# Mixer and FFN phase: release accounting for the transposed-activation uses of the two-deep PSUM pair ring

A Trainium2 kernel in raw Bass, reviewed for correctness before it was run.

## The reference

~~~python
import jax, jax.numpy as jnp
from jax import lax
import numpy as np
D_MODEL = 1024
BATCH = 1
SEQ = 2048
DEPTH = 1
ATT_HEADS = 8
ATT_KV_HEADS = 2
HEAD_DIM = 64
ATT_WIDTH = ATT_HEADS * HEAD_DIM
KV_WIDTH = ATT_KV_HEADS * HEAD_DIM
IDX_HEADS = 8
IDX_DIM = 64
TOPK_MAX = 256
Q_BLOCK = 128
ROPE_THETA = 500000.0
ROPE_FRACTION = 4
HG_HEADS = 4
HG_KDIM = 128
HG_VDIM = 128
HG_FWIDTH = HG_HEADS * HG_KDIM
HG_WIDTH = HG_HEADS * HG_VDIM
CHUNK = 64
MIX_WIDTH = ATT_WIDTH + HG_WIDTH
D_FF = ((-(-8 * D_MODEL // 3) + 255) // 256) * 256
NORM_EPS = 1e-6
IN_SPLITS = (ATT_WIDTH, KV_WIDTH, KV_WIDTH, IDX_HEADS * IDX_DIM, IDX_DIM, IDX_HEADS,
             HG_FWIDTH, HG_FWIDTH, HG_WIDTH, HG_WIDTH)
IN_WIDTH = sum(IN_SPLITS)
kernel_name = "hymba_dsa_hgrn2_sandwich_layer"
def rms_norm(x, gain):
    x32 = x.astype(jnp.float32)
    y = x32 * lax.rsqrt(jnp.mean(x32 * x32, axis=-1, keepdims=True) + NORM_EPS)
    return (y * gain.astype(jnp.float32)).astype(x.dtype)
def partial_rope(x, pos):
    d = x.shape[-1]
    rd = d // ROPE_FRACTION
    half = rd // 2
    inv = ROPE_THETA ** (-jnp.arange(half, dtype=jnp.float32) / half)
    ang = pos.astype(jnp.float32)[:, None] * inv[None, :]
    ang = ang.reshape((ang.shape[0],) + (1,) * (x.ndim - 3) + (half,))
    cos = jnp.cos(ang).astype(x.dtype)
    sin = jnp.sin(ang).astype(x.dtype)
    x1 = x[..., :half]
    x2 = x[..., half:rd]
    return jnp.concatenate([x1 * cos - x2 * sin, x2 * cos + x1 * sin, x[..., rd:]], axis=-1)
def split_columns(p):
    pts = []
    acc = 0
    for s in IN_SPLITS[:-1]:
        acc += s
        pts.append(acc)
    return jnp.split(p, pts, axis=-1)
def dsa_attention(q, k, v, qi, ki, wi):
    B, T = q.shape[0], q.shape[1]
    S = k.shape[1]
    topk = min(TOPK_MAX, S // 4)
    nb = T // Q_BLOCK
    key_pos = jnp.arange(S)
    group = ATT_HEADS // ATT_KV_HEADS
    def to_blocks(a):
        return jnp.swapaxes(a.reshape((B, nb, Q_BLOCK) + a.shape[2:]), 0, 1)
    qpos = jnp.arange(T).reshape(nb, Q_BLOCK)
    def block(args):
        qb, qib, wib, tpos = args
        rel = jax.nn.relu(jnp.einsum('bthd,bsd->btsh', qib, ki))
        iscore = jnp.einsum('btsh,bth->bts', rel, wib).astype(jnp.float32)
        causal = key_pos[None, :] <= tpos[:, None]
        iscore = jnp.where(causal[None], iscore, -jnp.inf)
        _, idx = lax.top_k(iscore, topk)
        valid = idx <= tpos[None, :, None]
        ksel = jax.vmap(lambda kk, ii: kk[ii])(k, idx)
        vsel = jax.vmap(lambda vv, ii: vv[ii])(v, idx)
        qg = qb.reshape(B, Q_BLOCK, ATT_KV_HEADS, group, HEAD_DIM)
        s = jnp.einsum('btgrd,btkgd->btgrk', qg, ksel).astype(jnp.float32) * (HEAD_DIM ** -0.5)
        s = jnp.where(valid[:, :, None, None, :], s, -jnp.inf)
        p = jax.nn.softmax(s, axis=-1).astype(v.dtype)
        o = jnp.einsum('btgrk,btkgd->btgrd', p, vsel)
        return o.reshape(B, Q_BLOCK, ATT_WIDTH)
    out = lax.map(block, (to_blocks(q), to_blocks(qi), to_blocks(wi), qpos))
    return jnp.swapaxes(out, 0, 1).reshape(B, T, ATT_WIDTH)
def hgrn2_chunkwise(q, k, v, logf):
    B, T, H, K = q.shape
    V = v.shape[-1]
    nc = T // CHUNK
    def chunks(a):
        return jnp.moveaxis(a.reshape(B, nc, CHUNK, H, a.shape[-1]), 1, 0)
    tri = jnp.tril(jnp.ones((CHUNK, CHUNK), dtype=bool))
    def step(state, inp):
        qc, kc, vc, gc = inp
        b = jnp.cumsum(gc, axis=1)
        o_inter = jnp.einsum('bthk,bhkv->bthv', qc * jnp.exp(b), state)
        diff = b[:, :, None] - b[:, None, :]
        decay = jnp.exp(jnp.where(tri[None, :, :, None, None], diff, -jnp.inf))
        a = jnp.einsum('bthk,bshk,btshk->bhts', qc, kc, decay)
        o_intra = jnp.einsum('bhts,bshv->bthv', a, vc)
        b_last = b[:, -1]
        new_state = jnp.exp(b_last)[..., None] * state + jnp.einsum(
            'bshk,bshv->bhkv', kc * jnp.exp(b_last[:, None] - b), vc)
        return new_state, o_inter + o_intra
    s0 = jnp.zeros((B, H, K, V), jnp.float32)
    _, o = lax.scan(step, s0, (chunks(q), chunks(k), chunks(v), chunks(logf)))
    return jnp.moveaxis(o, 0, 1).reshape(B, T, H, V)
def hgrn2_mixer(hq, hf, hi, hg, lb_param, out_gain, layer):
    B, T = hq.shape[0], hq.shape[1]
    lb = jnp.cumsum(jax.nn.softmax(lb_param.astype(jnp.float32), axis=0), axis=0)[layer]
    f = lb + (1.0 - lb) * jax.nn.sigmoid(hf.astype(jnp.float32))
    logf = jnp.log(f).reshape(B, T, HG_HEADS, HG_KDIM)
    k = (1.0 - f).reshape(B, T, HG_HEADS, HG_KDIM)
    q = jax.nn.silu(hq.astype(jnp.float32)).reshape(B, T, HG_HEADS, HG_KDIM)
    v = hi.astype(jnp.float32).reshape(B, T, HG_HEADS, HG_VDIM)
    o = hgrn2_chunkwise(q, k, v, logf)
    o = rms_norm(o, out_gain.reshape(HG_HEADS, HG_VDIM))
    o = o.reshape(B, T, HG_WIDTH) * jax.nn.silu(hg.astype(jnp.float32))
    return o.astype(hq.dtype)
def setup_inputs(seed: int = 0) -> dict:
    key = jax.random.key(seed)
    ks = jax.random.split(key, 13)
    f32 = jnp.float32
    def w(k, shape, fan_in):
        return jax.random.normal(k, shape, f32) * (fan_in ** -0.5)
    def gain(k, shape):
        return 1.0 + 0.02 * jax.random.normal(k, shape, f32)
    return {
        "x": jax.random.normal(ks[0], (BATCH, SEQ, D_MODEL), f32),
        "norm_pre_mix": gain(ks[1], (DEPTH, D_MODEL)),
        "w_in": w(ks[2], (DEPTH, D_MODEL, IN_WIDTH), D_MODEL),
        "w_out": w(ks[3], (DEPTH, MIX_WIDTH, D_MODEL), MIX_WIDTH),
        "norm_post_mix": gain(ks[4], (DEPTH, D_MODEL)),
        "hg_lower_bound": jax.random.normal(ks[5], (DEPTH + 1, HG_FWIDTH), f32),
        "hg_out_norm": gain(ks[6], (DEPTH, HG_WIDTH)),
        "norm_pre_ffn": gain(ks[7], (DEPTH, D_MODEL)),
        "w_gate": w(ks[8], (DEPTH, D_MODEL, D_FF), D_MODEL),
        "w_up": w(ks[9], (DEPTH, D_MODEL, D_FF), D_MODEL),
        "w_down": w(ks[10], (DEPTH, D_FF, D_MODEL), D_FF),
        "norm_post_ffn": gain(ks[11], (DEPTH, D_MODEL)),
    }
def reference(x, norm_pre_mix, w_in, w_out, norm_post_mix, hg_lower_bound, hg_out_norm,
              norm_pre_ffn, w_gate, w_up, w_down, norm_post_ffn):
    B, T, _ = x.shape
    pos = jnp.arange(T)
    idx_scale = (IDX_HEADS ** -0.5) * (IDX_DIM ** -0.5)
    for l in range(DEPTH):
        h = rms_norm(x, norm_pre_mix[l])
        proj = jnp.einsum('btd,de->bte', h, w_in[l])
        q, k, v, qi, ki, wi, hq, hf, hi, hg = split_columns(proj)
        q = partial_rope(q.reshape(B, T, ATT_HEADS, HEAD_DIM), pos)
        k = partial_rope(k.reshape(B, T, ATT_KV_HEADS, HEAD_DIM), pos)
        v = v.reshape(B, T, ATT_KV_HEADS, HEAD_DIM)
        qi = partial_rope(qi.reshape(B, T, IDX_HEADS, IDX_DIM), pos)
        ki = partial_rope(ki, pos)
        wi = wi * idx_scale
        att_out = dsa_attention(q, k, v, qi, ki, wi)
        hg_out = hgrn2_mixer(hq, hf, hi, hg, hg_lower_bound, hg_out_norm[l], l)
        mix = jnp.einsum('bte,ed->btd', jnp.concatenate([att_out, hg_out], axis=-1), w_out[l])
        x = x + rms_norm(mix, norm_post_mix[l])
        h2 = rms_norm(x, norm_pre_ffn[l])
        ff = jax.nn.silu(jnp.einsum('btd,df->btf', h2, w_gate[l])) * jnp.einsum('btd,df->btf', h2, w_up[l])
        ff = jnp.einsum('btf,fd->btd', ff, w_down[l])
        x = x + rms_norm(ff, norm_post_ffn[l])
    return x
_drawn_inputs = setup_inputs
def setup_inputs(seed=0):
    import zlib
    import numpy as np
    out = dict(_drawn_inputs(seed))
    spreads = {}
    factors = {'norm_post_mix': 3.496,
     'hg_out_norm': 3.459,
     'norm_pre_ffn': 3.443,
     'norm_post_ffn': 4.894}
    for name, (base, spread) in spreads.items():
        noise = np.random.default_rng([zlib.crc32(name.encode()), seed]).standard_normal(out[name].shape)
        drawn = base * np.exp(spread * noise) if base else spread * noise
        out[name] = __import__('jax').numpy.asarray(drawn.astype(out[name].dtype))
    for name, factor in factors.items():
        out[name] = (out[name] * factor).astype(out[name].dtype)
    return out
~~~

## The kernel before

This version deadlocked:

~~~text
DeadlockException: Deadlock detected!
simulate(): machine quiescent with 29 timeline(s) still parked — deadlock:
  core 0 I-10039: parked on SemWait { wait: SyncWait { sync_type: semaphore, id: 161, ant_name: Some("m_left_ready"), wait_mode: sem_ge_imm, wait_value: Some(4), wait_reg: None }, receive_overhead_ns: 35 }
  core 0 I-10041: parked on DeviceAcquire { device: Engine { engine: Pool, component: WAIT_STAGE }, role: OTHER, parts: DeviceParts { mask: 65535, mode: 0 } }
  core 0 I-10042: parked on DeviceAcquire { device: Engine { engine: Pool, component: WAIT_STAGE }, role: OTHER, parts: DeviceParts { mask: 65535, mode: 0 } }
  core 0 I-10043: parked on DeviceAcquire { device: Engine { engine: Pool, component: WAIT_STAGE }, role: OTHER, parts: DeviceParts { mask: 65535, mode: 0 } }
  core 0 I-10044: parked on DeviceAcquire { device: Engine { engine: Pool, component: WAIT_STAGE }, role: OTHER, parts: DeviceParts { mask: 65535, mode: 0 } }
  core 0 I-10046: parked on DeviceAcquire { device: Engine { engine: Pool, component: WAIT_STAGE }, role: OTHER, parts: DeviceParts { mask: 65535, mode: 0 } }
  core 0 I-10047: parked on DeviceAcquire { device: Engine { engine: Pool, component: WAIT_STAGE }, role: OTHER, parts: DeviceParts { mask: 65535, mode: 0 } }
  core 0 I-10049: parked on DeviceAcquire { device: Engine { engine: Pool, component: WAIT_STAGE }, role: OTHER, parts: DeviceParts { mask: 65535, mode: 0 } }
[cut]
~~~

Parts that the change does not touch are left out, as marked.

~~~python
from contextlib import ExitStack
import numpy as np
import concourse.bass as bass
from concourse import mybir
F32 = mybir.dt.float32
F32R = mybir.dt.float32r
BF16 = mybir.dt.bfloat16
ALU = mybir.AluOpType
ACT = mybir.ActivationFunctionType
AX_X = mybir.AxisListType.X
P = 128
T, D = 2048, 1024
NB = T // P
KD = D // P
HEADS, KV, HD = 8, 2, 64
GROUP = HEADS // KV
ATT = HEADS * HD
IH = 8
TOPK = 256
HG, HK = 4, 128
FF = 2816
NF = FF // P
EPS = 1e-6
ROPE = 8
THETA = 500000.0
SPLITS = (512, 128, 128, 512, 64, 8, 512, 512, 512, 512)
Q0, K0, V0, QI0, KI0, WI0, HQ0, HF0, HI0, HG0 = [sum(SPLITS[:n]) for n in range(10)]
IN_W = sum(SPLITS)
CHUNKS = [(HQ0 + 342 * n, 342) for n in range(5)] + [(HQ0 + 1710, 338)] + [(338 * n, 338) for n in range(4)]
NC_IN = len(CHUNKS)
NH_IN = 6
CW = 342
W_AT = [KD * sum(w for _, w in CHUNKS[:n]) for n in range(NC_IN)]
IDX_SCALE = (IH ** -0.5) * (HD ** -0.5)
SM_SCALE = HD ** -0.5
NEG = -1.0e30
TAKEN = -3.0e38
LEVELS = (64, 32, 16, 8, 4, 2, 1)
NM = len(LEVELS) + 1
SB = 512
NS = T // SB
TS = SB // P
# ... lines 43 to 62 left out
def project_hgrn_phase(nc, a, proj_d, mix_d):
    HG_COLS, AT_COLS = list(range(NH_IN)), list(range(NH_IN, NC_IN))
    PASSES = [(0, HG_COLS), (0, AT_COLS), (1, HG_COLS), (1, AT_COLS), (2, HG_COLS), (3, HG_COLS),
              (3, AT_COLS), (2, AT_COLS)]
    chunks = [(s, col) for s, cols in PASSES for col in cols]
    NPROD = 4 * len(chunks)
# ... lines 69 to 72 left out
    SLOTS = 9
# ... lines 74 to 78 left out
    for c in range(1, len(chunks)):
        if chunks[c][0] != chunks[c - 1][0]:
            for i, (load, norm) in enumerate(((-20, -11), (-18, -9), (-16, -7), (-4, -2))):
                e = len(tiles)
                tiles.append(4 * chunks[c][0] + i)
                turned_after[4 * c - 4 + i] = e
                normed_at[4 * c + norm] = e
                loaded_at.setdefault(4 * c + load, []).append(e)
                uses_tile[4 * c + i] = e
    NT = len(tiles)
    with ExitStack() as ctx:
        def sb(name, shape, dt=F32):
            return ctx.enter_context(nc.sbuf_tensor(name, shape, dt))
        def psum(name, shape):
            return ctx.enter_context(nc.psum_tensor(name, shape, F32))
        def sem(name):
            return ctx.enter_context(nc.semaphore("p_" + name))
# ... lines 96 to 138 left out
        SA = psum("SA_p", [P, 2, 1024])
        PJ = psum("PJ", [P, 3, 512])
        SD = psum("SD", [P, 512])
        first_in, w_in, const_in = sem("first_in"), sem("w_in"), sem("const_in")
        x_in = [sem(f"x_in{n}") for n in range(3)]
        row_in = [sem("row_in0"), sem("row_in1")]
        ss_ready, rstd_ready, xn_ready = sem("ss_ready"), sem("rstd_ready"), sem("xn_ready")
        h_hi_ready = sem("h_hi_ready")
        w_hi_ready, w_lo_ready = sem("w_hi_ready"), sem("w_lo_ready")
        tile_done, staged = sem("tile_done"), sem("staged")
        stored = [sem("stored0"), sem("stored1")]
        pool_step, dve_step = sem("pool_step"), sem("dve_step")
        bounds_step, sums_ready = sem("bounds_step"), sem("sums_ready")
        sa_full, sa_free_act, sa_free_dve = sem("sa_full"), sem("sa_free_act"), sem("sa_free_dve")
        sig_ready, logf_ready = sem("sig_ready"), sem("logf_ready")
        hq_ready, hk_ready, gg_ready = sem("hq_ready"), sem("hk_ready"), sem("gg_ready")
# ... lines 155 to 160 left out
        use, reader = {}, []
        def enter(key, who):
            use[key] = len(reader)
            reader.append(who)
        def enter_turns(first, end):
            for n in range(first, end):
                if n in turned_after:
                    enter(("xT", turned_after[n]), "dve")
        enter(("xT", 0), "dve")
        enter(("xT", 1), "dve")
        enter_turns(0, begin[0])
        for b in range(NB):
            ends = [begin[b]] + [slot_end(b, k) for k in range(SLOTS)]
            for k, what in enumerate((("hqk", "tail"), ("decay0",), ("decay1",), ("level0",), ("decay2",),
                                      ("level1",), ("decay3",), ("level2",), ("level3", "kv"))):
                for name in what:
                    enter((name, b), "act" if name in ("hqk", "tail") or name[:5] == "decay" else "dve")
                enter_turns(ends[k], ends[k + 1])
        def pair(key):
            return SA[:, use[key] % 2, :]
        def wait_pair_read(eng, n):
            done = reader[:n + 1].count(reader[n])
            eng.wait_ge(sa_free_act if reader[n] == "act" else sa_free_dve, done)
        def wait_pair_free(eng, key):
            if use[key] >= 2:
# ... lines 186 to 201 left out
        H_ROW = dict(q=0, f=512, i=1024, g=1536)
# ... lines 203 to 283 left out
        def _(act):
# ... lines 285 to 292 left out
            def split_hi(t):
                wait_pair_full(act, ("xT", t))
                s.activation(h_hi[:, :, t % 4 * P:(t % 4 + 1) * P], heads(pair(("xT", t)), KD), ACT.Copy)\
                 .then_inc(h_hi_ready, 1)
            def next_hi(c):
                act.wait_ge(w_in, 16 * (c + 1))
# ... lines 299 to 392 left out
        def _(dve):
            v = nc.vector
            link = linker(dve, dve_step)
            def normalise(t):
                dve.wait_ge(rstd_ready, t + 1)
                x = xt[:, t % 3, :]
                v.scalar_tensor_tensor(x, x, rstd[:, t % 4:t % 4 + 1], gain[:], ALU.mult, ALU.mult).then_inc(xn_ready, 1)
            def split_lo(t):
                dve.wait_ge(h_hi_ready, t + 1)
                to = slice(t % 4 * P, (t % 4 + 1) * P)
                v.tensor_tensor(h_lo[:, :, to], heads(pair(("xT", t)), KD), h_hi[:, :, to].bitcast(F32), ALU.subtract)\
                 .then_inc(sa_free_dve, 1)
            def w_low(c):
                dve.wait_ge(w_hi_ready, c + 1)
# ... lines 407 to 450 left out
            def levels(b, h):
# ... lines 452 to 455 left out
                v.tensor_tensor(am[:, h % 2], heads(pair((f"level{h}", b)), NM), pick[:], ALU.mult)\
                 .then_inc(sa_free_dve, 1)
                wait_pair_read(dve, use[f"level{h}", b])
                if n >= 2:
# ... lines 460 to 462 left out
            def new_state(b):
# ... lines 464 to 467 left out
                for h in range(HG):
                    last = v.scalar_tensor_tensor(state[:, (b + 1) % 2, h, :], state[:, b % 2, h, :], elast[:, h:h + 1],
                                                  heads(pair(("kv", b))[:, 0:512])[:, h, :], ALU.mult, ALU.add)
                last.then_inc(sa_free_dve, 1)
                wait_pair_read(dve, use["kv", b])
            def hgrn_half(b):
# ... lines 474 to 537 left out
        def _(pe):
            t = nc.tensor
            def turn(i):
                pe.wait_ge(xn_ready, i + 1)
                wait_pair_free(pe, ("xT", i))
                for k in range(KD):
# ... lines 544 to 646 left out
GROUPS = [(f, min(f + 4, NF)) for f in range(0, NF, 4)]
NG = len(GROUPS)
HID = 5
RING = 4
def mixer_phase(nc, a, proj_d, mix_d, x1_d, out):
    NK = lambda b: (b + 1) * P
    NCH = lambda b: -(-NK(b) // 512)
# ... lines 654 to 656 left out
    COUNTS = len(asked)
# ... lines 658 to 671 left out
    for x in items:
        if x[0] in ("out", "up", "down"):
            piece[x] = len(pieces)
            pieces.append(x)
    def read_by(x):
        return "act" if (x[0] == "out" and x[2] == 0) or (x[0] == "down" and x[2] == 0) else "dve"
# ... lines 678 to 689 left out
    for n, x in enumerate(items):
        if x in piece:
            for u in units_of(x):
                if u not in unit_no:
                    unit_no[u] = len(units)
                    units.append(u)
                    unit_first.append(n)
                    unit_last.append(n)
                unit_last[unit_no[u]] = n
    loads_after, splits_after = {}, {}
    for u in range(RING, len(units)):
        freed = unit_last[u - RING]
        loads_after.setdefault(freed, []).append(u)
        lag = 1 if items[freed][0] == "up" else 2 + (u % 2)
        splits_after.setdefault(max(freed, min(freed + lag, unit_first[u] - 1)), []).append(u)
    slots, weight = [], {}
    def slot(key, w):
        slots.append(key)
        weight[key] = w
    for b in range(NB):
# ... lines 710 to 735 left out
    with ExitStack() as ctx:
        def sb(name, shape, dt=F32):
            return ctx.enter_context(nc.sbuf_tensor(name, shape, dt))
# ... lines 739 to 742 left out
        def psum(name, shape):
            return ctx.enter_context(nc.psum_tensor(name, shape, F32))
        def sem(name):
            return ctx.enter_context(nc.semaphore("m_" + name))
# ... lines 747 to 752 left out
        KT = sb("KT", [P, 3, T], F32R)
        V = sb("V", [P, NB, KV * HD])
# ... lines 755 to 757 left out
        bias = sb("bias", [P, 2, T], BF16)
        ends = sb("ends", [P, 2])
        mid = sb("mid", [P, 1])
        cnt = sb("cnt", [P, 1])
        side = sb("side", [P, 2], mybir.dt.uint8)
        sign = sb("sign", [P, 2])
        goal = sb("goal", [P, 2])
        act_cnt = sb("act_cnt", [P, 1])
        act_sign = sb("act_sign", [P, 2])
        act_goal = sb("act_goal", [P, 2])
        left = sb("left", [P, 1])
        left_all = sb("left_all", [P, 1])
        left_int = sb("left_int", [P, 1], mybir.dt.int32)
        iota8 = sb("iota8", [P, 8])
        top8 = sb("top8", [P, 8])
        want8 = sb("want8", [P, 8])
        use8 = sb("use8", [P, 8], mybir.dt.uint8)
        prob = sb("prob", [P, 2, T])
        mxp = sb("mxp", [P, HEADS, 2])
        nmx = sb("nmx", [P, HEADS])
        den = sb("den", [P, HEADS])
        rden = sb("rden", [P, HEADS])
        pT = sb("pT", [P, 2, 512])
        rel = prob[:, 0, :].rearrange("p (n k) -> p n k", n=2)
        h_hi = sb("h2_hi", [P, KD, SB], F32R)
        h_lo = sb("h2_lo", [P, KD, SB], F32R)
        w_hi = sb("wd_hi", [P, RING, D], F32R)
        w_lo, w_raw = sb_two("wd_lo", [P, RING, D], "wd_raw", [P, RING, D])
        hid, tile = sb_two("hid", [P, HID, 2, SB], "tile", [P, HID, D])
        act_up = sb("act_up", [P, 2, SB])
        acc = sb("acc", [P, TS, D])
        gain = sb("gain", [P, D])
        ss = sb("ss_d", [P, 12])
        var = sb("var_d", [P, 12])
        rstd = sb("rstd_d", [P, 12])
        mhalf = sb("mhalf_d", [P, 1])
        SA = psum("SA", [P, 2, 1024])
        SC = psum("SC", [P, 512])
        PJ = psum("PJ_d", [P, 3, 512])
        const_in = sem("const_in")
        row_in = [sem("row_in0"), sem("row_in1")]
        pool_step, dve_step = sem("pool_step"), sem("dve_step")
        iota_ready = sem("iota_ready")
        rows_ready = sem("rows_ready")
        hi_out = sem("hi_out")
        doubled = {"q": sem("q_doubled"), "qi": sem("qi_doubled")}
        sa_full = sem("sa_full")
        sa_free_act, sa_free_dve, pt_ready = sem("sa_free_act"), sem("sa_free_dve"), sem("pt_ready")
        rel_read = sem("rel_read")
        bias_ready = sem("bias_ready")
        mid_ready, counted = sem("mid_ready"), sem("counted")
        left_ready, left_max = sem("left_ready"), sem("left_max")
        nmx_ready, prob_ready = sem("nmx_ready"), sem("prob_ready")
        pv_done = sem("pv_done")
        att_half = sem("att_half")
        stored = sem("stored")
        piece_done, pj_act, pj_dve = sem("piece_done"), sem("pj_act"), sem("pj_dve")
        w_in = [sem(f"w_in{n}") for n in range(RING)]
        w_hi_ready, w_lo_ready = sem("w_hi_ready"), sem("w_lo_ready")
        mix_in = [sem("mix_in0"), sem("mix_in1")]
        x_in = [sem(f"x_in{n}") for n in range(TS)]
        back_in = [sem(f"back_in{n}") for n in range(TS)]
        g_ffn_in, g_mix_in, g_out_in = sem("g_ffn_in"), sem("g_mix_in"), sem("g_out_in")
        tanh_ready, hid_hi_ready, hid_lo_ready = sem("tanh_ready"), sem("hid_hi_ready"), sem("hid_lo_ready")
        ss_ready, rstd_ready = sem("ss_ready"), sem("rstd_ready")
        x1_ready, xn_ready, h_hi_ready = sem("x1_ready"), sem("xn_ready"), sem("h_hi_ready")
        out_ready = sem("out_ready")
        x1_stored = [sem(f"x1_stored{n}") for n in range(TS)]
        out_stored = [sem(f"out_stored{n}") for n in range(TS)]
        use, reader, pt_order, idx_order, hi_order, h_order = {}, [], {}, {}, {}, {}
        def enter(key, who):
            use[key] = len(reader)
            reader.append(who)
        def openings(b):
            return ([("keys", 0)] if b == 0 else []) + ([("qi", b + 1)] if 2 <= b + 1 < NB else []) + \
                [("q", b)] + ([("keys", b + 1)] if b + 1 < NB else [])
        def enter_openings(b):
            for key in openings(b):
                hi_order[key] = len(hi_order)
                enter(key, "dve")
        def enter_scores(b, h):
            for p in range(pairs_of(b)):
                enter(("att", b, h, p), "dve")
        def enter_items(first, end):
            for x in items[first:end]:
                if x[0] == "turn":
                    h_order["mT", x[1], x[2]] = len(h_order)
                    enter(("mT", x[1], x[2]), "dve")
                if x[0] == "gap" and x[2] >= 1:
                    h_order["hT", x[1], x[2] - 1] = len(h_order)
                    enter(("hT", x[1], x[2] - 1), "dve")
        def enter_slot(key):
            enter_items(*fills.get(key, (0, 0)))
        enter_openings(0)
        for b in range(NB):
            for c in range(pairs_of(b + 1) if 2 <= b + 1 < NB else 0):
                for h in range(IH):
                    idx_order[b + 1, c, h] = len(idx_order)
                    enter(("idx", b + 1, c, h), "act")
                    if h % 4 == 3:
                        enter_slot(("i", b, c, h // 4))
            enter_scores(b, 0)
            enter_slot(("s", b))
            for h in range(HEADS):
                if h + 1 < HEADS:
                    enter_scores(b, h + 1)
                elif b + 1 < NB:
                    enter_openings(b + 1)
                enter_slot(("A", b, h))
                for p in range(pairs_of(b)):
                    for c in range(2 * p, min(2 * p + 2, NCH(b))):
                        pt_order[b, h, c] = len(pt_order)
                    enter(("pT", b, h, p), "pt")
                    enter_slot(("BC"[p], b, h))
        TAIL = (at["turn", NS - 1, 0], len(items))
        enter_items(*TAIL)
        def pair(key):
            return SA[:, use[key] % 2, :]
        pair_read = []
        counts = {"act": 0, "dve": 0}
        for key in use:
            who = reader[use[key]]
            if who == "pt":
                _, b, h, p = key
                pair_read.append((pt_ready, pt_order[b, h, min(2 * p + 1, NCH(b) - 1)] + 1))
            else:
                counts[who] += 1
                pair_read.append((sa_free_act if who == "act" else sa_free_dve, counts[who]))
        def wait_pair_read(eng, n):
            eng.wait_ge(*pair_read[n])
        def wait_pair_free(eng, key):
            if use[key] >= 2:
                wait_pair_read(eng, use[key] - 2)
        def wait_pair_full(eng, key):
            eng.wait_ge(sa_full, use[key] + 1)
        def wait(eng, semaphore, value):
            if value > 0:
                eng.wait_ge(semaphore, value)
        def wait_piece(eng, x):
            eng.wait_ge(piece_done, piece[x] + 1)
        def wait_piece_read(eng, x):
            eng.wait_ge(pj_act if read_by(x) == "act" else pj_dve, read_count[x])
        def linker(eng, step):
            count = [0]
            def link(ins):
                count[0] += 1
                ins.then_inc(step, 1)
                eng.wait_ge(step, count[0])
            return link
        def heads(ap, n):
            return ap.rearrange("p (h t) -> p h t", h=n)
        E0, E1, E2, L0, L1 = 2, 3, 4, 0, 1
        X_HOME, BACK_HOME = (E0, E1, L0, L1), (E2, L0, L1, E2)
        def mix_home(i):
            return (E0, E1)[i % 2]
        root_order = [("mix", 0), ("mix", 1), ("mix", 2), ("x1", 0), ("mix", 3), ("x1", 1), ("x1", 2), ("x1", 3),
                      ("ff", 0), ("ff", 1), ("ff", 2), ("ff", 3)]
        root_user = [({"mix": x1_ready, "x1": xn_ready, "ff": out_ready}[what], i) for what, i in root_order]
        def root_no(s, what, i):
            return 12 * s + root_order.index((what, i))
        def mix_slot(b):
            return (pt_order[b + 1, 0, 0] + 1) % 2 if b + 1 < NB else 0
        block = ctx.enter_context(nc.Block())
        @block.sync
        def _(sp):
            def load_att(b):
                if b >= 2:
                    wait_pair_full(sp, ("q", b - 2))
                sp.dma_start(row[:, b % 2, 0:HQ0], proj_d[b * P:(b + 1) * P, 0:HQ0]).then_inc(row_in[b % 2], 16)
            def store(b):
                sp.wait_ge(att_half, b + 1)
                sp.dma_start(mix_d[b * P:(b + 1) * P, 0:ATT], pT[:, mix_slot(b), :]).then_inc(stored, 16)
            def load_unit(u):
                kind, s = units[u][0:2]
                if u >= RING:
                    wait_piece(sp, items[unit_last[u - RING]])
                to = w_raw[:, u % RING, :]
                if kind == "up":
                    f, m = units[u][2:]
                    sp.dma_start(to, a["w_gu"][f, :, m * D:(m + 1) * D]).then_inc(w_in[u % RING], 16)
                else:
                    g, n, j = units[u][2:]
                    k0 = (4 * g + 2 * j) * P
                    src = a["w_out" if kind == "out" else "w_down"][k0:k0 + 2 * P, n * 512:(n + 1) * 512]
                    sp.dma_start(to.rearrange("p (j c) -> p j c", j=2), src.rearrange("(j p) c -> p j c", p=P))\
                      .then_inc(w_in[u % RING], 16)
            def load_mix(s, i):
                t = TS * s + i
                sp.wait_ge(stored, 16 * (t + 1))
                sp.dma_start(tile[:, mix_home(i), :], mix_d[t * P:(t + 1) * P, :]).then_inc(mix_in[i % 2], 16)
            def load_x(s, i):
# ... lines 949 to 954 left out
            def store_x1(s, i):
                t = TS * s + i
                sp.wait_ge(x1_ready, t + 1)
                sp.dma_start(x1_d[t * P:(t + 1) * P, :], acc[:, i, :]).then_inc(x1_stored[i], 16)
            def store_out(s, i):
# ... lines 960 to 964 left out
            def after(n):
                x = items[n]
                s = x[1]
                if x == ("turn", s, 0):
                    if s == 0:
                        load_mix(0, 0)
                        load_mix(0, 1)
                    wait_pair_full(sp, ("mT", s, 0))
                    load_mix(s, 2)
                    if s:
                        store_out(s - 1, 0)
                        load_back(s - 1, 3)
                if x == ("turn", s, 1):
                    wait_pair_full(sp, ("mT", s, 1))
                    load_mix(s, 3)
                    if s:
                        store_out(s - 1, 1)
                if x == ("turn", s, 2):
                    wait_pair_full(sp, ("mT", s, 2))
                    load_x(s, 0)
                    if s:
                        store_out(s - 1, 2)
                if x == ("turn", s, 3):
                    wait_pair_full(sp, ("mT", s, 3))
                    load_x(s, 1)
                    if s:
# ... lines 991 to 1115 left out
        def _(act):
# ... lines 1117 to 1170 left out
            def turned_high(key, i):
                wait_pair_full(act, key)
                s_.activation(h_hi[:, :, i * P:(i + 1) * P], heads(pair(key), KD), ACT.Copy).then_inc(h_hi_ready, 1)
            def after(n):
                x = items[n]
                s = x[1]
                if x[0] == "turn":
                    turned_high(("mT", s, x[2]), x[2])
                if x[0] in ("out", "down") and x[2] == 0:
                    half, i = x[3:]
# ... lines 1181 to 1183 left out
                    if half == 0 and x[0] == "down":
                        act.wait_ge(xn_ready, TS * s + i + 1)
                        act.wait_ge(x1_stored[i], 16 * (s + 1))
                    s_.activation(acc[:, i, half * 512:(half + 1) * 512], PJ[:, piece[x] % 3, :], ACT.Copy).then_inc(pj_act, 1)
                if x[0] == "out" and x[2:4] == (1, 1):
# ... lines 1189 to 1191 left out
                    if i >= 2:
                        act.wait_ge(x1_ready, TS * s + i - 1)
                        square(root_no(s, "x1", i - 2), i - 2)
                if x[0] == "gap":
                    if x[2] < 2:
                        act.wait_ge(x1_ready, TS * s + x[2] + 3)
                        square(root_no(s, "x1", 2 + x[2]), 2 + x[2])
                    if x[2] >= 1:
                        turned_high(("hT", s, x[2] - 1), x[2] - 1)
                if x[0] == "up":
                    f, m = x[2:]
# ... lines 1203 to 1253 left out
        def _(dve):
# ... lines 1255 to 1264 left out
            def low(key):
                what, b = key
                dve.wait_ge(hi_out, hi_order[key] + 1)
                if what == "keys":
                    cols = slice(b * P, (b + 1) * P)
                    v.tensor_tensor(KT[HD:P, :, cols], heads(pair(key)[0:HD, 0:3 * P], 3),
                                    KT[0:HD, :, cols].bitcast(F32), ALU.subtract).then_inc(sa_free_dve, 1)
                else:
                    to = (qT if what == "q" else qiT)[0:HD]
# ... lines 1274 to 1277 left out
                    v.tensor_tensor(to[:, 1], heads(pair(key)[0:HD], 8), to[:, 0].bitcast(F32),
                                    ALU.subtract).then_inc(sa_free_dve, 1)
            def accumulate(b, c, h):
                w = min(1024, NK(b) - 1024 * c)
# ... lines 1282 to 1309 left out
            def topk_part(t, part):
# ... lines 1311 to 1320 left out
                if part == 0:
                    v.tensor_reduce(ends[:, 0:1], score[:, 0:NK(t)], AX_X, ALU.max)
                    link(v.tensor_reduce(ends[:, 1:2], score[:, 0:NK(t)], AX_X, ALU.min))
                    link(v.tensor_tensor(score[:, own], score[:, own], causal[:], ALU.add))
                    v.memset(act_goal[:, 0:1], NK(t) - 2 * TOPK - 0.5)
                    v.memset(act_goal[:, 1:2], -(NK(t) - 2 * TOPK - 0.5))
                elif part < 10:
                    if part in answered:
                        answer(t, answered.index(part) + 1)
                    for _ in range(own_halvings[part - 1]):
                        halve(t)
                    if part in asked:
                        ask(t)
                elif part == 10:
                    if part in answered:
                        answer(t, COUNTS)
                    v.memset(score[:, NK(t):NK(t) + 8], TAKEN)
                    link(v.tensor_scalar(above, score[:, 0:NK(t)], ends[:, 0:1], None, ALU.is_gt,
                                         ALU.add, accum_out=cnt[:]))
                    v.tensor_scalar(left[:], cnt[:], -1.0, float(TOPK), ALU.mult, ALU.add).then_inc(left_ready, 1)
                    link(v.scalar_tensor_tensor(score[:, 0:NK(t)], above, TAKEN, score[:, 0:NK(t)],
                                                ALU.mult, ALU.add))
                else:
                    for ins in take8(t):
                        link(ins)
                    dve.wait_ge(left_max, t - 1)
                    link(v.tensor_copy(left_int[:], left_all[:]))
                    most = dve.value_load(left_int[0:1, 0:1], min_val=0, max_val=TOPK)
                    with dve.If(most > 8):
                        with dve.Fori(8, most, 8):
                            v.tensor_scalar(left[:], left[:], -8.0, None, ALU.add)
                            dve.drain()
                            for _ in take8(t):
                                dve.drain()
                    v.tensor_scalar(bias[:, t % 2, 0:NK(t)], score[:, 0:NK(t)], 2.0 / 3 * TAKEN, NEG, ALU.is_gt,
                                    ALU.mult).then_inc(bias_ready, 1)
            def scores(b, h):
                back = HEADS * b + h - 2
                if back >= 0:
                    bb, hh = divmod(back, HEADS)
                    wait_pair_full(dve, ("pT", bb, hh, pairs_of(bb) - 1))
                dve.wait_ge(bias_ready, b + 1)
                for p in range(pairs_of(b)):
                    key = ("att", b, h, p)
                    w = min(1024, NK(b) - 1024 * p)
                    cols = slice(1024 * p, 1024 * p + w)
                    wait_pair_full(dve, key)
                    v.tensor_tensor_reduce(prob[:, h % 2, cols], pair(key)[:, 0:w], bias[:, b % 2, cols], 1.0,
                                           TAKEN, ALU.add, ALU.max, mxp[:, h, p:p + 1]).then_inc(sa_free_dve, 1)
                wait_pair_read(dve, use[key])
                if pairs_of(b) == 2:
                    link(v.tensor_tensor(mxp[:, h, 0:1], mxp[:, h, 0:1], mxp[:, h, 1:2], ALU.max))
                v.tensor_scalar(nmx[:, h:h + 1], mxp[:, h, 0:1], -SM_SCALE, None, ALU.mult).then_inc(nmx_ready, 1)
            def attention_half(b):
                dve.wait_ge(pv_done, pt_order[b, HEADS - 1, NCH(b) - 1] + 1)
                link(v.reciprocal(rden[:], den[:]))
                v.tensor_tensor(pT[:, mix_slot(b), :].rearrange("p (h d) -> p h d", d=HD),
                                SC[:].rearrange("p (h d) -> p h d", d=HD),
                                rden[:].unsqueeze(2).broadcast_to([P, HEADS, HD]), ALU.mult).then_inc(att_half, 1)
            def split_unit(u):
                dve.wait_ge(w_hi_ready, u + 1)
                v.tensor_tensor(w_lo[:, u % RING, :], w_raw[:, u % RING, :], w_hi[:, u % RING, :].bitcast(F32), ALU.subtract).then_inc(w_lo_ready, 1)
            def turned_low(key, i):
                dve.wait_ge(h_hi_ready, h_order[key] + 1)
                tok = slice(i * P, (i + 1) * P)
                v.tensor_tensor(h_lo[:, :, tok], heads(pair(key), KD), h_hi[:, :, tok].bitcast(F32), ALU.subtract)\
                 .then_inc(sa_free_dve, 1)
            def hidden_low(s, f):
                dve.wait_ge(hid_hi_ready, NF * s + f + 1)
                v.scalar_tensor_tensor(hid[:, f % HID, 1, :], act_up[:, f % 2, :], 0.5, hid[:, f % HID, 0, :].bitcast(F32),
                                       ALU.mult, ALU.subtract).then_inc(hid_lo_ready, 1)
            def scaled(n, i, to):
                dve.wait_ge(rstd_ready, n + 1)
                return v.scalar_tensor_tensor(to, acc[:, i, :], rstd[:, n % 12:n % 12 + 1], gain[:], ALU.mult, ALU.mult)
            def add_mix(s, i):
                wait_piece_read(dve, ("out", s, 1, 1, i))
                dve.wait_ge(g_mix_in, 16 * (s + 1))
                link(scaled(root_no(s, "mix", i), i, acc[:, i, :]))
                dve.wait_ge(x_in[i], 16 * (s + 1))
                v.tensor_tensor(acc[:, i, :], acc[:, i, :], tile[:, X_HOME[i], :], ALU.add).then_inc(x1_ready, 1)
            def norm_x1(s, i):
                n = root_no(s, "x1", i)
                dve.wait_ge(x1_ready, TS * s + i + 1)
                dve.wait_ge(g_ffn_in, 16 * (s + 1))
                dve.wait_ge(rstd_ready, n + 1)
                v.scalar_tensor_tensor(tile[:, X_HOME[i], :], acc[:, i, :], rstd[:, n % 12:n % 12 + 1], tile[:, E2, :],
                                       ALU.mult, ALU.mult).then_inc(xn_ready, 1)
            def finish(s, i):
                wait_piece_read(dve, ("down", s, NG - 1, 1, i))
                dve.wait_ge(g_out_in, 16 * (s + 1))
                link(scaled(root_no(s, "ff", i), i, acc[:, i, :]))
                dve.wait_ge(back_in[i], 16 * (s + 1))
                v.tensor_tensor(acc[:, i, :], acc[:, i, :], tile[:, BACK_HOME[i], :], ALU.add).then_inc(out_ready, 1)
            def after(n):
                x = items[n]
                s = x[1]
                if n and items[n - 1][0] == "up" and items[n - 1][3] == 1:
                    hidden_low(s, items[n - 1][2])
                if x[0] == "turn":
                    turned_low(("mT", s, x[2]), x[2])
                    if s and x[2] < TS - 1:
                        finish(s - 1, x[2] + 1)
                if x[0] in ("out", "down") and x[2] > 0:
                    half, i = x[3:]
                    wait_piece(dve, x)
                    wait_piece_read(dve, (x[0], s, x[2] - 1, half, i))
                    to = acc[:, i, half * 512:(half + 1) * 512]
                    v.tensor_tensor(to, to, PJ[:, piece[x] % 3, :], ALU.add).then_inc(pj_dve, 1)
                if x[0] == "out" and x[2:4] == (1, 1) and x[4] >= 1:
                    add_mix(s, x[4] - 1)
                if x[0] == "gap":
                    if x[2] == 0:
                        add_mix(s, TS - 1)
                    if x[2] >= 2:
                        turned_low(("hT", s, x[2] - 2), x[2] - 2)
                    if x[2] < TS:
                        norm_x1(s, x[2])
                    else:
                        turned_low(("hT", s, TS - 1), TS - 1)
                if x[0] == "up":
                    f, m = x[2:]
                    au = act_up[:, f % 2, :]
                    if m == 0:
                        dve.wait_ge(tanh_ready, NF * s + f + 1)
                        v.scalar_tensor_tensor(au, au, 1.0, PJ[:, piece[x] % 3, :], ALU.add, ALU.mult).then_inc(pj_dve, 1)
                    else:
                        wait_piece(dve, x)
                        wait_piece_read(dve, ("up", s, f, 0))
                        v.tensor_tensor(au, au, PJ[:, piece[x] % 3, :], ALU.mult).then_inc(pj_dve, 1)
                if x == ("down", s, NG - 1, 1, 1):
                    finish(s, 0)
                for u in splits_after.get(n, []):
# ... lines 1453 to 1461 left out
            for b in range(NB):
# ... lines 1463 to 1471 left out
                for h in range(HEADS):
                    if h + 1 < HEADS:
                        scores(b, h + 1)
                    elif b + 1 < NB:
                        for key in openings(b + 1):
                            low(key)
# ... lines 1478 to 1490 left out
        def _(pe):
# ... lines 1492 to 1494 left out
            def take(key):
                assert use[key] == len(taken), key
                taken.append(key)
                wait_pair_free(pe, key)
            def open_split(key):
# ... lines 1500 to 1551 left out
            def item(n):
                x = items[n]
                s = x[1]
                if x[0] == "turn":
                    pe.wait_ge(mix_in[x[2] % 2], 16 * (2 * s + x[2] // 2 + 1))
                    turn(("mT", s, x[2]), tile[:, mix_home(x[2]), :])
                if x[0] == "gap" and x[2] >= 1:
                    pe.wait_ge(xn_ready, TS * s + x[2])
                    turn(("hT", s, x[2] - 1), tile[:, X_HOME[x[2] - 1], :])
                if x not in piece:
                    return
# ... lines 1563 to 1568 left out
                if x[0] == "up":
                    f, m = x[2:]
                    if f == 0 and m == 0:
                        wait_pair_read(pe, use["hT", s, TS - 1])
                    r = unit_no[x] % RING
                    for c in range(KD):
# ... lines 1575 to 1582 left out
                if x[0] == "out":
                    if g == 0 and half == 0:
                        wait_pair_read(pe, use["mT", s, i])
                    parts = range(4 * g, 4 * g + 4)
                else:
# ... lines 1588 to 1604 left out
            for b in range(NB):
# ... lines 1606 to 1617 left out
                for h in range(HEADS):
                    if h + 1 < HEADS:
                        scores(b, h + 1)
                    elif b + 1 < NB:
                        for key in openings(b + 1):
                            open_split(key)
# ... lines 1624 to 1636 left out
def build(nc, a, out):
    proj_d = nc.dram_tensor("proj_d", [T, IN_W], F32, kind="Internal").ap()
    mix_d = nc.dram_tensor("mix_d", [T, D], F32, kind="Internal").ap()
    project_hgrn_phase(nc, a, proj_d, mix_d)
    x1_d = nc.dram_tensor("x1_d", [T, D], F32, kind="Internal").ap()
    mixer_phase(nc, a, proj_d, mix_d, x1_d, out)
_INS = ["x", "norm_pre_mix", "w_in", "w_out", "norm_post_mix", "hg_lower_bound", "hg_out_norm",
        "norm_pre_ffn", "w_gu", "w_down", "norm_post_ffn"]
def kernel(**inputs):
# ... lines 1646 to 1656 left out
    a = {n: nc.dram_tensor(f"in_{n}", v.shape, mybir.dt.from_np(v.dtype), kind="ExternalInput").ap()
         for n, v in arrays.items()}
    out = nc.dram_tensor("out_y", (1, T, D), F32, kind="ExternalOutput").ap()
# ... lines 1660 to 1663 left out
~~~

## The change

The mixer phase shares two PSUM pairs in `SA` among attention scores, index scores, probability transposes and the activation transposes (`mT`, `hT`) that feed the output and FFN matmuls. VectorE takes the low half of an `hT` transpose one gap later than TensorE produces it, so its reads do not follow the order in which pairs are used. The change gives activation transposes their own release semaphore, `h_lo_ready`, counted by `h_order`. `sa_free_dve` then counts only the reads that VectorE makes in use order, which removes the deadlock.

~~~diff
--- before.py
+++ after.py
@@ -819,9 +819,10 @@
         back_in = [sem(f"back_in{n}") for n in range(TS)]
         g_ffn_in, g_mix_in, g_out_in = sem("g_ffn_in"), sem("g_mix_in"), sem("g_out_in")
         tanh_ready, hid_hi_ready, hid_lo_ready = sem("tanh_ready"), sem("hid_hi_ready"), sem("hid_lo_ready")
         ss_ready, rstd_ready = sem("ss_ready"), sem("rstd_ready")
-        x1_ready, xn_ready, h_hi_ready = sem("x1_ready"), sem("xn_ready"), sem("h_hi_ready")
+        x1_ready, xn_ready = sem("x1_ready"), sem("xn_ready")
+        h_hi_ready, h_lo_ready = sem("h_hi_ready"), sem("h_lo_ready")
         out_ready = sem("out_ready")
         x1_stored = [sem(f"x1_stored{n}") for n in range(TS)]
         out_stored = [sem(f"out_stored{n}") for n in range(TS)]
         use, reader, pt_order, idx_order, hi_order, h_order = {}, [], {}, {}, {}, {}
@@ -841,12 +842,12 @@
         def enter_items(first, end):
             for x in items[first:end]:
                 if x[0] == "turn":
                     h_order["mT", x[1], x[2]] = len(h_order)
-                    enter(("mT", x[1], x[2]), "dve")
+                    enter(("mT", x[1], x[2]), "h")
                 if x[0] == "gap" and x[2] >= 1:
                     h_order["hT", x[1], x[2] - 1] = len(h_order)
-                    enter(("hT", x[1], x[2] - 1), "dve")
+                    enter(("hT", x[1], x[2] - 1), "h")
         def enter_slot(key):
             enter_items(*fills.get(key, (0, 0)))
         enter_openings(0)
         for b in range(NB):
@@ -879,8 +880,10 @@
             who = reader[use[key]]
             if who == "pt":
                 _, b, h, p = key
                 pair_read.append((pt_ready, pt_order[b, h, min(2 * p + 1, NCH(b) - 1)] + 1))
+            elif who == "h":
+                pair_read.append((h_lo_ready, h_order[key] + 1))
             else:
                 counts[who] += 1
                 pair_read.append((sa_free_act if who == "act" else sa_free_dve, counts[who]))
         def wait_pair_read(eng, n):
@@ -1383,9 +1386,9 @@
             def turned_low(key, i):
                 dve.wait_ge(h_hi_ready, h_order[key] + 1)
                 tok = slice(i * P, (i + 1) * P)
                 v.tensor_tensor(h_lo[:, :, tok], heads(pair(key), KD), h_hi[:, :, tok].bitcast(F32), ALU.subtract)\
-                 .then_inc(sa_free_dve, 1)
+                 .then_inc(h_lo_ready, 1)
             def hidden_low(s, f):
                 dve.wait_ge(hid_hi_ready, NF * s + f + 1)
                 v.scalar_tensor_tensor(hid[:, f % HID, 1, :], act_up[:, f % 2, :], 0.5, hid[:, f % HID, 0, :].bitcast(F32),
                                        ALU.mult, ALU.subtract).then_inc(hid_lo_ready, 1)
~~~

## The check

The check is the build for the chip, then a run in the instruction-level simulator with its race detector on. The run must end, and the outputs must be finite and agree with the reference within bounds. The ways it can end:

A. it passes
B. a data race: two accesses to the same memory (SBUF, PSUM or DRAM) that nothing orders, a PSUM bank conflict among them
C. a semaphore race: a wait that different increments can meet, or an increment or clear that is not ordered with a wait and can change what the wait sees
D. deadlock or hang: instructions wait on each other for ever, whether the build finds the cycle, the simulator stops, or the run times out
E. NaN or inf turns up in an output or on the way
F. wrong values: finite, but they differ from the reference by more than the check allows
G. a read of memory that was never written or still holds another tile's data, or an access out of bounds
H. the build refuses the kernel: no space, an operand or instruction that the hardware rules do not allow, or a check of the builder such as low-precision accumulation
I. the chip stops the program with an error

## The review, before the run

**What the old version did.** At gap k TensorE turns `("hT", s, k-1)`, but VectorE does `turned_low(("hT", s, x[2] - 2), ...)`. When a `scores` call falls between two gaps, VectorE reads `att` before the older `hT`. `wait_pair_read(dve, use[key])` then demanded a `sa_free_dve` count that included a read VectorE had not yet issued, so it waited on itself. The hang fits: Pool waits for the fourth `left_ready`, which is t = 5 in block 4, where the first strip's gaps can run.

**Counts after the change, checked safe.**
- `turned_low` runs in `h_order`: `mT` 0..3, then `hT` 0 at gap 2, 1 at gap 3, and 2 and 3 at gap 4. The value `h_order[key] + 1` is exact for each.
- ScalarE raises `h_hi_ready` in the same order.
- `sa_free_dve` now counts only `att` and the opening reads, which VectorE performs in use order.
- The waits before `out` and the first `up` go through `wait_pair_read`, so they follow the new semaphore. The last `hT` count covers all four tiles, and `h_hi` through VectorE's own wait.
- Id 161 for `m_left_ready` plus about 46 later semaphores stays below 256.

**Data and numerics, checked safe.** The arithmetic is unchanged. `h_lo` is rewritten only after a new transpose, which TensorE issues behind the earlier matmuls. `xn_ready` orders `norm_x1` before each turn. In the tail the gaps run with no attention between them: `hT2` needs `hT0` read at gap 2, and VectorE gets there unaided.

**Least trusted: the ring has only two pairs, while the VectorE read is one gap late.** `wait_pair_free` makes use n+2 wait for the read of use n. An `hT` of gaps 1 to 3 at use n is released only at the next gap. If VectorE must consume use n+2 before that gap, a cycle forms, whichever semaphore counts the read.

In a block with one score pair (4 to 7) the order is att(h+1), A, pT(h), B, att(h+2).
- A gap in B(h) gives hT = n and att(h+2) = n+1. The next gap in A(h+1) is n+2, and VectorE releases `hT` there. This works.
- A gap in A(h) works if the next gap is no later than B(h).

From block 8, NK = 1152 and there are two score pairs. The order is A, pT0, B, pT1, C, att(h+2,0), att(h+2,1), A.
- Take gap k (1 to 3) in C(h), with `hT` at n. The two score pairs are n+1 and n+2.
- TensorE stops before att(h+2,1) on `h_lo_ready`.
- VectorE is in `scores(b, h+2)` at `wait_pair_full(dve, key)` for p = 1, which TensorE never fills.
- The releasing `turned_low` belongs to gap k+1, after `scores`. Neither engine can move.
- A gap in B(h) followed by one in A(h+1) also fails, because att(h+2,0) is then n+2.

For strips 1 and 2 it is therefore safe only if gaps 1 to 4 do not straddle a score step, roughly all inside one head's A, B and C. A strip has 4 turns, 16 outs, 5 gaps, 44 ups and 48 downs: 117 items. Four such blocks offer about 116 slots, so near one item per slot. Five gaps at one per slot must cross a head boundary. The fill code is omitted, so several gaps could share a slot, but the old hang implies that gaps already straddle a `scores` call in block 4. Nothing shown keeps gaps together or adds an earlier release.

**Other risks.** A new race is unlikely, since each read still raises a semaphore that TensorE waits on before reuse. No shape, dtype or operand rule changes.

Chances: A 29%, B 4%, C 2%, D 59%, E 1%, F 2%, G 1%, H 1%, I 1%.

Forecast: D

## The result

The version read memory that it had not written, or went out of bounds.

~~~text
RuntimeError: Attempt to read data for sbuf tensor wd_lo (id: 85) accessed memory that's potentially conflicting with
  - wd_raw_9005 (line 742, 
~~~

## The repair

A later version passed the same check. Against the failing version:

~~~diff
--- before.py
+++ after.py
@@ -690,24 +690,26 @@
     for n, x in enumerate(items):
         if x in piece:
             for u in units_of(x):
                 if u not in unit_no:
                     unit_no[u] = len(units)
                     units.append(u)
                     unit_first.append(n)
                     unit_last.append(n)
                 unit_last[unit_no[u]] = n
-    loads_after, splits_after = {}, {}
+    loads_after, splits_after, split_at = {}, {}, 0
     for u in range(RING, len(units)):
         freed = unit_last[u - RING]
         loads_after.setdefault(freed, []).append(u)
         lag = 1 if items[freed][0] == "up" else 2 + (u % 2)
-        splits_after.setdefault(max(freed, min(freed + lag, unit_first[u] - 1)), []).append(u)
+        split_at = max(freed, split_at, min(freed + lag, unit_first[u] - 1))
+        assert split_at < unit_first[u]
+        splits_after.setdefault(split_at, []).append(u)
     slots, weight = [], {}
     def slot(key, w):
         slots.append(key)
         weight[key] = w
     for b in range(NB):
         for c in range(pairs_of(b + 1) if 2 <= b + 1 < NB else 0):
             w = min(1024, NK(b + 1) - 1024 * c) / 1024
             slot(("i", b, c, 0), 4.2 * w)
             slot(("i", b, c, 1), 4.2 * w)
@@ -1428,24 +1430,22 @@
                     wait_piece(dve, x)
                     wait_piece_read(dve, (x[0], s, x[2] - 1, half, i))
                     to = acc[:, i, half * 512:(half + 1) * 512]
                     v.tensor_tensor(to, to, PJ[:, piece[x] % 3, :], ALU.add).then_inc(pj_dve, 1)
                 if x[0] == "out" and x[2:4] == (1, 1) and x[4] >= 1:
                     add_mix(s, x[4] - 1)
                 if x[0] == "gap":
                     if x[2] == 0:
                         add_mix(s, TS - 1)
-                    if x[2] >= 2:
-                        turned_low(("hT", s, x[2] - 2), x[2] - 2)
                     if x[2] < TS:
                         norm_x1(s, x[2])
-                    else:
-                        turned_low(("hT", s, TS - 1), TS - 1)
+                    if x[2] >= 1:
+                        turned_low(("hT", s, x[2] - 1), x[2] - 1)
                 if x[0] == "up":
                     f, m = x[2:]
                     au = act_up[:, f % 2, :]
                     if m == 0:
                         dve.wait_ge(tanh_ready, NF * s + f + 1)
                         v.scalar_tensor_tensor(au, au, 1.0, PJ[:, piece[x] % 3, :], ALU.add, ALU.mult).then_inc(pj_dve, 1)
                     else:
                         wait_piece(dve, x)
                         wait_piece_read(dve, ("up", s, f, 0))
~~~

## Which parts matter

Each of these was run through the same check:

- only the part of the repair at lines 699 to 699 (from `loads_after, splits_after = {}, {}`) of the failing version: read memory that it had not written, or went out of bounds, as before
- only the part of the repair at lines 1437 to 1442 (from `if x[2] >= 2:`) of the failing version: read memory that it had not written, or went out of bounds, as before
- the repair without its part at lines 704 to 704 (from `splits_after.setdefault(max(freed, min(freed + lag, unit_first[u] - 1)`) of the failing version: read memory that it had not written, or went out of bounds, as before
- the repair without its part at lines 1437 to 1442 (from `if x[2] >= 2:`) of the failing version: deadlocked ("DeadlockException: Deadlock detected! / simulate(): machine quiescent with 27 timeline(s) still parked — deadlock: /   core 0 I-10183: parked on SemWait { wait: SyncWait { sync_type: semaphore, id: 161, ant_name: Some("m_left_ready"), wait_mode: sem_ge_imm, wait_value: Some(8), wait_reg: None }, receive_overhead_ns: 35 }")

## Why

**The fault is in how the weight units are split, in lines the diff did not touch.** Unit u lives in ring slot `u % RING`. `load_unit` puts the raw weights in `w_raw`. `split_unit(u)` writes `w_lo` from them and raises `w_lo_ready` by one. `w_lo, w_raw = sb_two(...)` makes the two in one call, and the tool reports them as conflicting memory. So from the landing of the load until `split_unit(u)` has run, a reader of `w_lo` in that slot finds the raw weights.

Progress is a bare count. `dve.wait_ge(w_hi_ready, u + 1)` shows the convention: "u + 1" means unit u only if units are split in ascending order. TensorE's wait on `w_lo_ready` is among the omitted lines; the same convention is inferred for it.

**The schedule does not keep that order.** The place is `max(freed, min(freed + lag, unit_first[u] - 1))`, with `lag = 1 if items[freed][0] == "up" else 2 + (u % 2)`. Suppose an odd unit u reuses a slot freed by a `down` at item n. Suppose unit u+1 reuses one freed by an `up` at item n+1.
- Unit u is split after item n+3, unless `unit_first` pulls it earlier.
- Unit u+1 is split after item n+2.
- If units u-3 to u are four consecutive `up` items, `unit_first[u]` is n+4 and the clamp allows n+3.

VectorE then splits u+1 first, and `w_lo_ready` reaches u+1 with unit u still raw. TensorE's wait for unit u is met. It reads `w_lo` in a slot last loaded as `w_raw`, which fits the tool's "read data for sbuf tensor wd_lo" and "wd_raw_9005". This is an illustration, because the item order is omitted and the message names no unit.

**Why it appeared now.** The version before stopped at `left_ready` 4. The new release count let the run go on to the first bad read. The change did not create the fault.

**What the runs decide.**
- Lines 699 and 704 remove the read. `split_at = max(freed, split_at, ...)` makes the places non-decreasing, and units that share a place are appended in ascending order. The count names the unit again, so this is a cure and does not just silence the check.
- The repair without line 704 still made the bad read. Line 699 alone did too, since it only creates the variable.
- The new assert refuses a schedule that splits a unit at or after its first use. Whether it matters by itself was not run.

**The change at 1437 to 1442 has nothing to do with this read.** Alone it gave the same failure. The repair without it deadlocked, with a wait for `left_ready` 8 parked, taken to be Pool's as in the first hang. By `dve.wait_ge(left_max, t - 1)`, that value belongs to t = 9.

That is a second fault. In code order VectorE runs `scores` first and the `turned_low` of the next gap later. TensorE fills the second score pair only after that `turned_low` frees its slot. VectorE in `scores` waits for that pair to be full, so each waits for the other. Reading `hT` in the gap that produces it breaks the cycle.

This cycle is argued from the code. The printed tool text shows only the wait for `left_ready`, and VectorE's `left_ready` increments come later in its program.

**Not settled:** which unit was read early, and whether `w_hi` was ever read out of order as well.

## On a chip

Yes, by the code: where TensorE ran ahead of the late split it would use raw weights in place of the low part, so roughly the whole weight would be added twice, with no error. The Trainium skill's "Trainium Architecture — The Big Picture" says engines are ordered only through semaphores, and here the count is met too early. The version also holds the `hT` cycle, so a chip run would probably hang instead of returning those values; neither was run on a chip.

## The review in hindsight

The review named a real fault, but not the one met first. Its step "From block 8, NK = 1152 and there are two score pairs" fits the run of the repair without lines 1437 to 1442. That run deadlocked at `left_ready` 8, which is t = 9. The hang lay behind an earlier failure.

The miss is under "Data and numerics, checked safe". It opens with "The arithmetic is unchanged" and then follows `h_lo`, `xn_ready` and the gaps in the tail. It did not look at the weight ring, which lies outside the diff. The old version had stopped at `left_ready` 4, so code that runs after that point had no passing run behind it.

The split schedule of the weight ring was printed, though not the item order or TensorE's wait. `lag = 1 if items[freed][0] == "up" else 2 + (u % 2)` gives neighbouring units different delays, and nothing keeps their places ascending. `dve.wait_ge(w_hi_ready, u + 1)` treats a count as a unit number. Working out n+3 against n+2 at a change from `down` to `up` would have shown that the order can invert. The `sb_two` line hinted at what an early reader would find. G received 1%.

## What to carry to other kernels

When a change clears a deadlock, review the code that runs after the old stopping point as if it were new, because the run that hung did not test it. Where a counting semaphore stands for "item u is ready", check that every producer issues items in ascending u. A schedule built as freed place plus a varying lag can break that order; check it, for instance with a running maximum and an assert that each place still precedes the first use. Where raw and derived data share a buffer, an early wake-up can read the raw data.
